# A change to a kernel

A Trainium2 kernel in raw Bass. Each change is traced through the code before it is run; then its result is given, and at the end why.

## The inputs

From the reference program:

~~~python
D_MODEL = 1024
BATCH = 1
SEQ = 512
DEPTH = 2
GRID_W = 64
CTX_LEN = 256
N_MOD = 9
D_FF = 2816
MACARON = 0.5
A_HEADS = 8
QK_NOPE = 64
QK_ROPE = 32
V_DIM = 64
Q_RANK = 384
KV_RANK = 256
A_WIDTH = A_HEADS * V_DIM
ATTN_SCALE = 1.0 / math.sqrt(QK_NOPE + QK_ROPE)
ROPE_BASE = 10000.0
Q_BLOCK = 128
CHUNK = 128
B_GROUPS = 4
B_GROUP_CH = 128
B_WIDTH = B_GROUPS * B_GROUP_CH
OFF_KV = Q_RANK
OFF_KR = Q_RANK + KV_RANK
OFF_B = OFF_KR + QK_ROPE
IN_E = OFF_B + 2 * B_WIDTH
CONV_W = 31
LN_EPS = 1e-5
RMS_EPS = 1e-6
ALPHA = (2 * DEPTH) ** 0.25
BETA = (8 * DEPTH) ** -0.25
N_EVEN = (DEPTH + 1) // 2
N_ODD = DEPTH // 2
_first_inputs = first_inputs
_narrow_inputs = first_inputs
DEPTH_2 = 1
GLA_HEADS = 4
GLA_DK = 128
GLA_DV = 128
GLA_RANK = 16
GLA_TAU = 16.0
GLA_CHUNK = 16
DIL_PATTERNS = ((128, 1), (512, 4), (2048, 16))
DIL_GROUPS = 3
DIL_HEADS = 4
DIL_DH = 128
DIL_BLOCK = 128
N_GROUPS = 4
EXPERTS_PER_GROUP = 8
N_EXPERTS = N_GROUPS * EXPERTS_PER_GROUP
TOP_K = 2
def setup_inputs(seed=0):
    out = dict(first_inputs(seed))
    for name, value in second_inputs(seed + 1).items():
        if name != "x":
            out[name + "_2"] = value
    return out
def setup_inputs(seed=0):
    import zlib
    import numpy as np
    out = dict(_drawn_inputs(seed))
    spreads = {}
    factors = {'gla_out_norm_g_2': 3.579,
     'dil_q_norm_g_2': 8.0,
     'dil_k_norm_g_2': 8.0,
     'b_branch_gate_2': 8.0,
     'b_router_group_2': 6.793,
     'b_router_expert_2': 6.36,
     'norm2_g_2': 2.827}
    for name, (base, spread) in spreads.items():
        noise = np.random.default_rng([zlib.crc32(name.encode()), seed]).standard_normal(out[name].shape)
        drawn = base * np.exp(spread * noise) if base else spread * noise
        out[name] = jnp.asarray(drawn.astype(out[name].dtype))
    for name, factor in factors.items():
        out[name] = (out[name] * factor).astype(out[name].dtype)
    return out
~~~

## The kernel

This version passes the check below. Parts that the changes do not touch are left out, as marked.

~~~python
import math
from contextlib import ExitStack
import concourse.bass as bass
from concourse import mybir
P = 128
ACT = mybir.ActivationFunctionType
ALU = mybir.AluOpType
AXX = mybir.AxisListType.X
F32 = mybir.dt.float32
F32R = mybir.dt.float32r
U32 = mybir.dt.uint32
I32 = mybir.dt.int32
D = 1024
KD = D // P
S = 512
C = 256
T0 = S + C
ST = S // P
# ... lines 19 to 38 left out
EXPERTS = 32
# ... lines 40 to 224 left out
        at = (1 - r % 2) * D + (r // 2) * 256 + i * 512
# ... lines 226 to 261 left out
        sb = lambda n, shape, dt=F32: st.enter_context(nc.sbuf_tensor(n, shape, dt))
# ... lines 263 to 398 left out
        for at, width in halves:
# ... lines 400 to 429 left out
        sb = lambda n, shape, dt: st.enter_context(nc.sbuf_tensor(f"{name}_{n}", shape, dt))
# ... lines 431 to 685 left out
        sb = lambda n: st.enter_context(k.nc.sbuf_tensor(f"{name}_{n}", [P, KD], F32))
        self.k, self.ledger, self.gain, self.shift, self.source = k, ledger, *columns, k.X
        self.h_hi, self.h_lo = operand
        self.R, self.ssq, self.sq, self.z = bufs
# ... lines 690 to 733 left out
        R = self.R[:, self.half(u)]
# ... lines 735 to 737 left out
        self.inc(act.activation(R, R, ACT.Exp, scale=-0.5), "root", u)
# ... lines 739 to 775 left out
        at = self.half(u)
# ... lines 777 to 856 left out
        at = self.half(u)
# ... lines 858 to 898 left out
        at = self.half(u)
# ... lines 900 to 980 left out
        bank = (Y if c >= n else U if c % 2 else G)
# ... lines 982 to 1106 left out
        before = sum(extras_of(n, self.extra)[:c])
# ... lines 1108 to 1416 left out
        at = SLOT * (2, 0, 1)[c]
# ... lines 1418 to 1487 left out
    def __init__(self, nb, gate, order, bank, following, first=0, done=None, free=(4, 6), sums=(3, 4, 1), adds=None):
        self.nb, self.gate, self.order, self.bank, self.following, self.first = nb, gate, order, bank, following, first
# ... lines 1490 to 1625 left out
        self.nb, self.following, self.after, self.order = nb, following, after, [list(range(KD))] * 2
# ... lines 1627 to 1660 left out
        nb, after = self.nb, self.after
# ... lines 1662 to 1684 left out
        sb = lambda n, shape, dt=F32: st.enter_context(nc.sbuf_tensor(f"trunk_{n}", shape, dt))
# ... lines 1686 to 1693 left out
        at = [W.taken]
# ... lines 1695 to 1707 left out
        n11.idle.update(mean=5, lo=(4, 0))
# ... lines 1709 to 1868 left out
    before = k.X[:, 0, 0:T] if m == 1 else k.x_sum[:, 0:T]
# ... lines 1870 to 1875 left out
        sb = lambda n, shape: st.enter_context(k.nc.sbuf_tensor(f"n00_{n}", shape, F32))
        self.k, self.segments, self.z, self.idx = k, segments, z, idx
        self.sq, self.ssq, self.R = *squares, sb("rstd", [P, T0])
# ... lines 1879 to 1892 left out
        for at, n in halves:
# ... lines 1894 to 1919 left out
        for i, (which, at, n, kk) in enumerate(self.steps()):
# ... lines 1921 to 1950 left out
        which, at, n, kk = self.steps()[i]
# ... lines 1952 to 1956 left out
        for i, (which, at, n, kk) in enumerate(self.steps()):
# ... lines 1958 to 1974 left out
        sb = lambda n, shape: st.enter_context(k.nc.sbuf_tensor(f"{name}_{n}", shape, F32R))
# ... lines 1976 to 2067 left out
        x_hi, x_lo, at = self.rhs[source]
# ... lines 2069 to 2278 left out
        sb = lambda n, shape: st.enter_context(nc.sbuf_tensor(n, shape, F32))
# ... lines 2280 to 2372 left out
        sb = lambda n, shape: outer.enter_context(nc.sbuf_tensor(n, shape, F32))
# ... lines 2374 to 2380 left out
def even_heads(k, QT, KT, V, AB, CQ, CKV, KR, UT, VT, WS, BS, rope, swap, loaded):
    nc, a = k.nc, k.a
    QUAD = HEADS // 2
    with ExitStack() as st:
        sb = lambda n, shape: st.enter_context(nc.sbuf_tensor(n, shape, F32))
# ... lines 2386 to 2475 left out
def latent_attention(k, QT, KT, V, AB, P_hi, P_lo):
# ... lines 2477 to 2479 left out
    with ExitStack() as st:
        sb = lambda n, shape: st.enter_context(nc.sbuf_tensor(n, shape, F32))
# ... lines 2482 to 2484 left out
        s_sc, s_mx, s_nm, s_exp, s_ri, s_pa, s_pd, s_t, s_hi, s_lo, s_pv, s_low, s_o = (
# ... lines 2486 to 2493 left out
        def _(pe):
# ... lines 2495 to 2501 left out
            def turn(n):
# ... lines 2503 to 2512 left out
                ins.then_inc(s_t, 1)
# ... lines 2514 to 2582 left out
        def _(act):
            def expo(n):
                act.wait_ge(s_nm, n + 1)
                if n >= 8:
                    act.wait_ge(s_t, NK * ((n - 4) // 4))
# ... lines 2588 to 2593 left out
            def high(n):
                kt = n % NK
                act.wait_ge(s_t, n + 1)
# ... lines 2597 to 2622 left out
        R, OG = (room[:, at:at + GH * S].rearrange("p (h t) -> p h t", h=GH) for at in (0, GH * S))
# ... lines 2624 to 2657 left out
        self.before = {g: sb(f"decay_before_in_{g}", [P, N]) for g in self.LEVELS}
# ... lines 2659 to 2688 left out
        sb = lambda n, shape: st.enter_context(nc.sbuf_tensor(n, shape, F32))
# ... lines 2690 to 2813 left out
        sb = lambda n, shape: st.enter_context(nc.sbuf_tensor(f"gs_{n}", shape, F32))
# ... lines 2815 to 2940 left out
        sb = lambda n, shape: st.enter_context(nc.sbuf_tensor(n, shape, F32))
# ... lines 2942 to 3017 left out
def dilated_scores(k, dil, shared, OA):
# ... lines 3019 to 3024 left out
    with ExitStack() as st:
        sb = lambda n, shape: st.enter_context(nc.sbuf_tensor(n, shape, F32))
# ... lines 3027 to 3030 left out
        s_root, s_rq, s_sc, s_bias, s_nm, s_exp, s_ri, s_p, s_t, s_c, s_o, s_oc = (
# ... lines 3032 to 3043 left out
        def _(pe):
# ... lines 3045 to 3055 left out
            def turn(n, c):
# ... lines 3057 to 3064 left out
                ins.then_inc(s_t, 1)
# ... lines 3066 to 3091 left out
        def _(dve):
# ... lines 3093 to 3095 left out
            def score(n):
# ... lines 3097 to 3100 left out
                if n >= 3:
                    dve.wait_ge(s_t, first_lump[n - 2])
# ... lines 3103 to 3122 left out
        def _(act):
# ... lines 3124 to 3134 left out
            def copies(n):
# ... lines 3136 to 3138 left out
                for c in range(lumps[t]):
                    w = min(4, len(tiles[t]) - 4 * c) * P
                    act.wait_ge(s_t, first_lump[n] + c + 1)
# ... lines 3142 to 3156 left out
                if n + 2 < N:
                    expo(n + 2)
                if n:
                    copy_out(n - 1)
            copy_out(N - 1)
def merge_branches(k, OG, OA, MX):
    nc = k.nc
    b = norm_columns(k, "b_branch_gate_2")
    with ExitStack() as st:
        sb = lambda n, shape: st.enter_context(nc.sbuf_tensor(n, shape, F32))
        G, t1 = sb("branch_gates", [P, 2, 2, S]), sb("branch_tmp", [P, 2, S])
        parts = Parts(k, st, "merge", (OG, GH), (OA, GH), loaded=k.h_dram)
        jobs, gate_job = [], {}
        def weigh(s, dve, m, x, value, gate):
            if x == 0:
                return dve.tensor_tensor(MX[:, m, :], value, gate, ALU.mult)
            s.link(dve, dve.tensor_tensor(t1[:, m % 2, :], value, gate, ALU.mult))
            return dve.tensor_tensor(MX[:, m, :], t1[:, m % 2, :], MX[:, m, :], ALU.add)
        for x in range(2):
            w = parts.chunk(GH)
            for m in range(2):
                def keep(dve, bank, s, m=m, x=x):
                    return dve.tensor_copy(G[:, m, x, :], bank[:, 0:S])
                jobs.append(Job(parts.product(w, m, 1 + x, first=m == 0), dve=keep, chunk=w))
        for x in range(2):
            w = parts.chunk()
            for m in range(2):
                def gate_in_bank(act, bank, s, m=m, x=x):
                    return act.activation(bank[:, 0:S], bank[:, 0:S], ACT.Sigmoid, bias=b(KD * x + m))
                def gated(dve, bank, s, m=m, x=x):
                    return weigh(s, dve, m, x, bank[:, 0:S], G[:, m, x, :])
                jobs.append(Job(parts.product(w, m, first=m == 0 and x == 0), act=gate_in_bank, dve=gated, chunk=w))
        for c in range(1, 4):
            pair = (2 * c, 2 * c + 1)
            for x in range(2):
                w = parts.chunk()
                for m in pair:
                    def gate(act, bank, s, m=m, x=x):
                        act.wait_ge(s.dve, 4 * (m // 2) + m % 2 + 2 * x + 1)
                        return act.activation(G[:, m % 2, x, :], bank[:, 0:S], ACT.Sigmoid, bias=b(KD * x + m))
                    gate_job[m, x] = len(jobs)
                    jobs.append(Job(parts.product(w, m % 2), act=gate, chunk=w))
            for x in range(2):
                w = parts.chunk(GH)
                for m in pair:
                    def mix(dve, bank, s, m=m, x=x):
                        dve.wait_ge(s.act, s.acts_before(gate_job[m, x]))
                        return weigh(s, dve, m, x, bank[:, 0:S], G[:, m % 2, x, :])
                    jobs.append(Job(parts.product(w, m % 2, 1 + x), dve=mix, chunk=w))
        product_stage(k, "merge", jobs, used=[0], parts=parts, tiles_first=GH, ahead=15, behind=5)
EMPTY = 1 << 15
def mixture(k, MX, out):
    nc, a = k.nc, k.a
    k.rows_dram = nc.dram_tensor("normed_rows", (S, D), F32).ap()
    k.slots_dram = nc.dram_tensor("slots_tokens", (P, ROUNDS * QUADS * SETS), U32).ap()
    k.expert_out = nc.dram_tensor("expert_outputs", (2 * S, D), F32).ap()
    k.gates_dram = nc.dram_tensor("chosen_gates", (2 * S, 1), F32).ap()
    with ExitStack() as st:
        sb = lambda n, shape, dt=F32: st.enter_context(nc.sbuf_tensor(n, shape, dt))
# ... lines 3216 to 3228 stand in the diff
        base = k.weights.taken
        k.raw = [room[:, c, :] for c in (8, 9)] + [k.weights.ring[:, (base + c) % SLOTS, :] for c in range(SLOTS)] + \
            [room[:, c, :] for c in range(8)] + [to_rows(MX)[:, SLOT * c:SLOT * c + SLOT] for c in (0, 1)]
        k.raw_landed = [k.sem(f"ex_raw_landed{c}") for c in range(ROOM)]
        k.gathered = [k.sem(f"ex_gathered{i}") for i in range(SETS)]
        project_and_route(k, MX, XR, HR, operands, slot_rows, chances, pairs, ids, tokens)
        experts(k, XR, HR, last_rows, slot_rows, chances, pairs, ids, tokens, gates, out)
QUADS, QUAD, SETS, ROUNDS = EXPERTS // 4, 4, 3, 6
NB = ROUNDS * SETS
PHASES, ROOM = 6, 16
CHUNKS = PHASES * QUAD
def load_expert_chunk(k, sp, u, c, first):
    f, j = divmod(c, QUAD)
    if f >= 4:
        src = k.a["w_down_2"][0].rearrange("e (p k) n -> p e k n", p=P)[:, span(first + j, 1), 2 * (f % 2):2 * (f % 2) + 2, :]
    else:
        w = k.a["w_gate_2" if f < 2 else "w_up_2"][0]
        src = w.rearrange("e (p k) n -> p e k n", p=P)[:, span(first + j, 1), 4 * (f % 2):4 * (f % 2) + 4, :]
    slot = (CHUNKS * u + c) % ROOM
    sp.dma_start(k.raw[slot], src.rearrange("p e k n -> p (e k n)")).then_inc(k.raw_landed[slot], 16)
def project_and_route(k, MX, XR, HR, operands, slot_rows, chances, pairs, ids, tokens):
    nc, a, W = k.nc, k.a, k.weights
    gain = norm_columns(k, "norm2_g_2")
    LG = NG + EXPERTS
    with ExitStack() as st:
        sb = lambda n, shape, dt=F32: st.enter_context(nc.sbuf_tensor(n, shape, dt))
        x_hi, x_lo = (operands[:, at:at + 2, :].rearrange("p a (b t) -> p (a b) t", b=4) for at in (0, 2))
        w_hi, w_lo = operands[:, 4:6, :], operands[:, 6:8, :]
        WR, BR = sb("rt_w_router", [P, KD, LG]), sb("rt_b_router", [P, LG])
        before, eid, gid = sb("rt_before", [P, P]), sb("rt_expert_ids", [P, EXPERTS]), sb("rt_gid", [P, EXPERTS])
        LT, lg = sb("rt_logits_t", [P, S]), sb("rt_logits", [P, ST, LG])
        rstd = sb("rt_rstd", [P, ST])
        GL, EL = sb("rt_group_logits", [P, ST, EG]), sb("rt_expert_logits", [P, ST, EXPERTS])
        top, topi, gi = sb("rt_top", [P, ST, 8]), sb("rt_topi", [P, ST, 8], U32), sb("rt_group", [P, ST, 8], U32)
        gtop, gif = sb("rt_gtop", [P, ST, 8]), sb("rt_gif", [P, ST])
        neg, eg, (ex, gs) = sb("rt_neg", [P, ST]), sb("rt_eg", [P, ST, NG]), chances
        m1, idf = sb("rt_m1", [P, ST, EXPERTS]), sb("rt_idf", [P, 2, ST])
        hot, both, sel = sb("rt_hot", [P, 2, ST, EXPERTS]), sb("rt_both", [P, ST, EXPERTS]), sb("rt_sel", [P, 2, ST, EXPERTS])
        loc, locs, blk = sb("rt_loc", [P, 2 * ST]), sb("rt_loc_in_block", [P, 2 * ST]), sb("rt_block", [P, 2 * ST])
        ge, lt = sb("rt_of_block", [P, 2 * ST, NB]), sb("rt_past", [P, 2 * ST, NB])
        numbers, ends = sb("rt_numbers", [P, NB]), sb("rt_ends", [P, NB])
        first_lane, lanes, quad = sb("rt_first_lane", [P, EXPERTS]), sb("rt_lanes", [P, 2 * ST]), sb("rt_quad", [P, 2 * ST, QUADS])
        lane, idv = sb("rt_lane", [P, P]), sb("rt_id_values", [P, 2 * ST])
        at_slot, first_ids, later_ids = slot_rows
        idsf = sb("rt_ids_f", [P, QUADS * SETS])
        cmax, pf = sb("rt_cmax", [P, 1]), sb("rt_pf", [P, ROUNDS])
        sem = lambda n: k.sem(f"rt_{n}")
        s_whi, s_wlo, s_xhi, s_xlo, s_out, s_add, s_xg, s_sq, s_sum, s_ss, s_var, s_root, s_rt = (
            sem("w_hi"), sem("w_lo"), sem("x_hi"), sem("x_lo"), sem("projected"), sem("added"), sem("gained"), sem("squared"),
            sem("square_sum"), sem("sums"), sem("variance"), sem("log"), sem("root"))
        s_ld, s_lt, s_t, s_ca, s_lg, s_ch, s_act, s_rk, s_rows, s_iota, s_gn, s_slot, s_ids = (
            sem("load"), sem("logits_t"), sem("turned"), sem("rows_copied"), sem("logits"), sem("chain"), sem("act"), sem("ranks"),
            sem("rows"), sem("iota"), sem("gates"), sem("at_slot"), sem("slot_ids"))
        s_count, s_tokens, s_go = sem("count"), sem("tokens"), sem("go")
        block = st.enter_context(nc.Block())
        squares = to_rows(XR).rearrange("p (m t) -> p m t", m=KD)
        bank = lambda m: k.PS[m % 4][:, 0:512]
        LOGITS, LGT = k.PS[0][0:LG, 512:1024], k.PS[3][:, 512:1024]
        BOTH_SUMS = k.PS[1][:, 512:512 + 2 * ST].rearrange("p (x t) -> p t x", x=2)
        SUMS, LAST_SUMS = k.PS[1][:, 512:512 + ST], k.PS[1][:, 512 + ST:512 + 2 * ST]
        TURN = lambda j: k.PS[2][:, 512 * (j % 2):512 * (j % 2) + 512]
        RANK, COUNT = k.PS[0][:, 0:ST * EXPERTS], k.PS[0][:, 512:512 + EXPERTS]
        IDS = k.PS[1][:, 0:QUADS * SETS]
        base = W.taken
        PIECES = 2
        pieces = lambda n: [slice(SLOT * x // PIECES, SLOT * (x + 1) // PIECES) for x in range(PIECES)] if n == 0 else [slice(0, SLOT)]
        @block.sync
        def _(sp):
            sp.dma_start(WR[:, :, 0:NG], rows_of(a["w_router_group_2"][0])).then_inc(s_ld, 16)
            sp.dma_start(WR[:, :, NG:], rows_of(a["w_router_expert_2"][0])).then_inc(s_ld, 16)
            sp.dma_start(BR[:, 0:NG], a["b_router_group_2"].partition_broadcast(P)).then_inc(s_ld, 16)
            sp.dma_start(BR[:, NG:], a["b_router_expert_2"].partition_broadcast(P)).then_inc(s_ld, 16)
            sp.dma_start(before[:], a["k_before"]).then_inc(s_ld, 16)
            sp.dma_start(eid[:], a["k_expert"]).then_inc(s_ld, 16)
            sp.dma_start(gid[:], a["k_group"]).then_inc(s_ld, 16)
            W.ahead(sp, lambda i, r: (s_wlo, SLOTS * i + r + PIECES))
            for c in range(2):
                load_expert_chunk(k, sp, 0, c, 0)
            for c in range(SLOTS):
                sp.wait_ge(s_wlo, c + PIECES)
                load_expert_chunk(k, sp, 0, 2 + c, 0)
            sp.wait_ge(s_out, KD)
            for c in range(6, 8):
                load_expert_chunk(k, sp, 0, c, 0)
# ... lines 3313 to 3319 stand in the diff
        def _(pe):
            def logits(m):
                if m == 0:
                    pe.wait_ge(s_ld, 16 * 7)
                pe.wait_ge(s_xg, m + 1)
                ins = pe.matmul(LOGITS, WR[:, m, :], MX[:, m, :], start=m == 0, stop=m == KD - 1)
                if m == KD - 1:
                    ins.then_inc(s_lg, 1)
            idle_products(k, pe, bank(0), 14)
            for m in range(KD):
                if m:
                    pe.wait_ge(s_wlo, m // 2 + PIECES)
                if m >= 4:
                    pe.wait_ge(s_add, m - 3)
                hi, lo = (wide(w[:, m // 2 % 2, :]) for w in (w_hi, w_lo))
                for kk in range(KD):
                    if m == 0:
                        pe.wait_ge(s_wlo, kk * PIECES // KD + 1)
                        pe.wait_ge(s_xlo, kk + 1)
                    at = slice((m % 2) * P, (m % 2 + 1) * P)
                    ins = split_product(pe, bank(m), hi[:, kk, at], lo[:, kk, at], x_hi[:, kk, :], x_lo[:, kk, :], [(0, S)], kk == 0, kk == KD - 1)
                ins.then_inc(s_out, 1)
                if m:
                    logits(m - 1)
            pe.wait_ge(s_sum, KD - 2)
            for t in range(ST):
                pe.matmul(SUMS[:, t:t + 1], squares[:, 0, t * P:(t + 1) * P], k.ones[:, 0:1], start=True, stop=True)
            logits(KD - 1)
            pe.wait_ge(s_sq, KD)
            for t in range(ST):
                ins = pe.matmul(LAST_SUMS[:, t:t + 1], squares[:, KD - 1, t * P:(t + 1) * P], k.ones[:, 0:1], start=True, stop=True)
            ins.then_inc(s_ss, 1)
            pe.wait_ge(s_lt, 1)
            for t in range(ST):
                ins = pe.transpose(LGT[:, 64 * t:64 * t + LG], LT[0:LG, t * P:(t + 1) * P], k.ident[0:LG, 0:LG])
            ins.then_inc(s_lg, 1)
            for j in range(2 * ST):
                t, half = divmod(j, 2)
                if j >= 2:
                    pe.wait_ge(s_ca, j - 1)
                for c in range(4):
                    ins = pe.transpose(TURN(j)[:, c * P:(c + 1) * P], MX[:, 4 * half + c, t * P:(t + 1) * P], k.ident[:])
                ins.then_inc(s_t, 1)
            pe.wait_ge(s_rk, 1)
            by_tile = lambda x: x.rearrange("p t e -> p (t e)")
            pe.matmul(RANK, before[:], by_tile(both[:]), start=True, stop=False)
            for t in range(ST - 1):
                ins = pe.matmul(RANK[:, EXPERTS * (t + 1):], k.ones[:], both[:, t:t + 1, :].broadcast_to([P, ST - 1 - t, EXPERTS]),
                                start=False, stop=t == ST - 2)
            ins.then_inc(s_rk, 1)
            for t in range(ST):
                ins = pe.matmul(COUNT, k.ones[:], both[:, t, :], start=t == 0, stop=t == ST - 1)
            ins.then_inc(s_count, 1)
            for j in range(2 * ST):
                if j % ST == 0:
                    pe.wait_ge(s_slot, j // ST + 2)
                ins = pe.matmul(IDS, at_slot[:, j, :], first_ids[:, j, :], start=j == 0, stop=j == 2 * ST - 1)
            ins.then_inc(s_ids, 1)
            idle_products(k, pe, bank(3), 2)
        @block.scalar
        def _(act):
# ... lines 3381 to 3395 left out
            for m in range(KD):
                act.wait_ge(s_add, m + 1)
                act.activation(MX[:, m, :], k.X[:, m, 0:S], ACT.Copy, scale=gain(m)).then_inc(s_xg, 1)
# ... lines 3399 to 3406 left out
            for j in range(2 * ST):
                t, half = divmod(j, 2)
                act.wait_ge(s_t, j + 1)
# ... lines 3410 to 3417 left out
        def _(dve):
# ... lines 3419 to 3487 left out
            def slots(out, at, w):
# ... lines 3489 to 3491 left out
                return dve.tensor_tensor(out.rearrange("p j (q b) -> p j q b", q=QUADS), quad[:].unsqueeze(3).broadcast_to([P, 2 * ST, QUADS, w]),
                                         ge[:, :, at].unsqueeze(2).broadcast_to([P, 2 * ST, QUADS, w]), ALU.mult)
            dve.tensor_tensor(locs[:], loc[:], lanes[:], ALU.add)
            link(dve.tensor_tensor(lt[:], by_block(loc[:], NB), ends[:].unsqueeze(1).broadcast_to([P, 2 * ST, NB]), ALU.is_ge))
            link(dve.tensor_reduce(blk[:], lt[:], AXX, ALU.add))
            link(dve.scalar_tensor_tensor(locs[:], blk[:], -float(BLOCK), locs[:], ALU.mult, ALU.add))
            slots(first_ids, 0, SETS).then_inc(s_slot, 1)
            for half in range(2):
                js = slice(half * ST, half * ST + ST)
                dve.tensor_tensor(at_slot[:, js, :], lane[:].unsqueeze(1).broadcast_to([P, ST, P]), locs[:, js].unsqueeze(2).broadcast_to([P, ST, P]),
# ... lines 3502 to 3506 left out
            link(dve.tensor_scalar(cmax[:], cmax[:], float(QUADS // 2), None, ALU.mult))
            link(dve.tensor_copy(pairs[:], cmax[:]))
            dve.wait_ge(s_ids, 1)
            link(dve.tensor_scalar(idsf[:], IDS, 0.0, EMPTY + 1.0, ALU.is_equal, ALU.mult))
            link(dve.scalar_tensor_tensor(idsf[:], IDS, -1.0, idsf[:], ALU.add, ALU.add))
            early = slice(0, QUADS * SETS)
            link(dve.tensor_copy(ids[:, early], idsf[:]))
            dve.tensor_scalar(tokens[:, early], ids[:, early], EMPTY + S - 1, None, ALU.bitwise_and).then_inc(s_tokens, 1)
            link(slots(later_ids, SETS, NB - SETS))
        @block.gpsimd
        def _(pool):
            pool.iota(lane[:], pattern=[[1, P]], base=0, channel_multiplier=0, allow_small_or_imprecise_dtypes=True).then_inc(s_iota, 1)
            pool.iota(idv[:], pattern=[[S, 2], [P, ST]], base=1, channel_multiplier=1, allow_small_or_imprecise_dtypes=True).then_inc(s_iota, 1)
            pool.iota(numbers[:], pattern=[[1, NB]], base=0, channel_multiplier=0, allow_small_or_imprecise_dtypes=True).then_inc(s_iota, 1)
            pool.iota(ends[:], pattern=[[BLOCK, NB]], base=BLOCK, channel_multiplier=0, allow_small_or_imprecise_dtypes=True).then_inc(s_iota, 1)
            pool.iota(first_lane[:], pattern=[[0, QUADS], [BLOCK, QUAD]], base=0, channel_multiplier=0,
# ... lines 3523 to 3536 left out
def experts(k, XR, HR, last_rows, slot_rows, chances, pairs, ids, tokens, gates, out):
    nc = k.nc
    raw, landed = k.raw, k.raw_landed
    with ExitStack() as st:
        sb = lambda n, shape, dt=F32: st.enter_context(nc.sbuf_tensor(n, shape, dt))
        id_now = [sb(f"ids_now{i}", [P, SETS], U32) for i in range(2)]
        quarter_now = [sb(f"quarters_now{i}", [P, QUAD, SETS], U32) for i in range(2)]
        quarters = to_rows(XR)[:, SETS * KD * P:SETS * KD * P + QUAD * ROUNDS * QUADS * SETS].bitcast(U32).rearrange("p (j c) -> p j c", j=QUAD)
        quarter_of = sb("quarter_of", [P, 1])
        quarter_rows = k.rows_dram.rearrange("s (q w) -> (s q) w", q=4)
        id_last, token_last, gate_last = sb("ids_last", [P, SETS], U32), sb("tokens_last", [P, SETS]), sb("gates_last", [P, SETS])
        XG = HR[:, 0:SETS, :]
        XQ = lambda s, j: XG[:, s, D // 4 * j:D // 4 * j + D // 4]
        EVERY_EIGHTH = lambda s, kk: XG[:, s, :].rearrange("p (c b) -> p b c", b=KD)[:, kk, :]
        XT = to_rows(XR)[:, 0:SETS * KD * P].rearrange("p (s k c) -> p s k c", s=SETS, k=KD)
        HE = lambda s: k.X[:, 2 * s:2 * s + 2, S:]
        HT = lambda s: HR[:, SETS, DE * s:DE * s + DE].rearrange("p (a c) -> p a c", a=2) if s < 2 else k.X[:, 6:8, S:]
        block_of = lambda x, f: x[:, f // 2, P * (f % 2):P * (f % 2) + P]
        by_row = lambda x: x.rearrange("p (q a b) -> p a b q", a=2, b=2)
        by_block = lambda x: x.rearrange("p a (b q) -> p a b q", b=2)
        YS = sb("y_slots", [P, SETS, D])
        at_slot, _, later_rows = slot_rows
        ratio, sums = chances
        idsf = sb("later_ids_f", [P, QUADS, NB - SETS])
        LATER = k.PS[1][:, 512:512 + QUADS * (NB - SETS)]
        sem = lambda n: k.sem(f"ex_{n}")
        s_first, s_set, s_xt, s_xc, s_silu, s_he, s_ht, s_hc, s_ya, s_yb = (
            sem("first_half"), sem("set_done"), sem("x_turned"), sem("x_copied"), sem("silu"), sem("hidden"),
            sem("h_turned"), sem("h_copied"), sem("y_left"), sem("y_right"))
        s_xg, s_ys = k.gathered, [sem(f"scattered{i}") for i in range(SETS)]
        s_tok, s_id, s_go, s_xr, s_xra = sem("quarters_now"), sem("ids_now"), sem("go"), sem("x_rows"), sem("x_rows_act")
        s_put, s_spread, s_lane_of, s_quarters = sem("tokens_put_away"), sem("tokens_spread"), sem("quarter_of"), sem("quarters")
        s_y = [sem(f"chosen{t}") for t in range(ST)]
        s_later, s_ids, s_gates, s_ch = sem("later_slots"), sem("later_ids"), sem("gates"), sem("chain")
        s_landed, s_gd, s_gate, s_clear, s_lane, s_token, s_hot = (
            sem("rows_landed"), sem("gates_stored"), sem("gates_last"), sem("last_ids"), sem("lanes"), sem("last_token"), sem("last_hot"))
        s_yhi, s_ylo, s_1, s_2, s_own, s_sum, s_store = (
            sem("y_hi"), sem("y_lo"), sem("first_choice"), sem("second_choice"), sem("last_rows"), sem("sums"), sem("stored"))
        lanes = k.x_sum[:, 0:S]
        chosen = k.expert_out.rearrange("(c t p) d -> p c t d", c=2, p=P)
        taken = lambda t: k.weights.ring[:, t, :].rearrange("p (c d) -> p c d", c=2)
        y_hi = lambda s: last_rows[:, (8, 9, 0)[s], 0:D]
        y_lo = lambda s: last_rows[:, (8, 9, 0)[s], D:2 * D]
        hot = lambda s: last_rows[:, 1, S * s:S * s + S]
        rows = out[0].rearrange("(t p) d -> p t d", p=P)
        OWN = lambda t: k.PS[(3, 0, 1, 2)[t]]
        block = st.enter_context(nc.Block())
        G, U, Y = (lambda s: k.PS[s][:, 0:DE]), (lambda s: k.PS[s][:, DE:]), (lambda s: k.PS[s])
        C = [k.PS[3][:, 0:512], k.PS[3][:, 512:]]
        last_round = lambda eng: eng.value_load(pairs[0:1, 0:1], min_val=0, max_val=(ROUNDS - 1) * QUADS // 2)
        LAST = QUADS // 2 - 1
        of = lambda p, u, per, n: 2 * per * p + per * u + n
        @block.sync
        def _(sp):
            def phase_done(p, u, f):
                if f % 2:
                    sp.wait_ge(s_set, of(p, u, 9, 3 * (f // 2) + 3))
                else:
                    sp.wait_ge(s_first, of(p, u, 3, f // 2 + 1))
            def loads(p, u, phases=PHASES):
                for f in range(phases):
                    phase_done(p, u, f)
                    for j in range(QUAD):
                        if f < 2:
                            load_expert_chunk(k, sp, u, QUAD * (f + 4) + j, 8 * (p % 4) + 4 * u)
                        elif u == 0:
                            load_expert_chunk(k, sp, 1, QUAD * (f - 2) + j, 8 * (p % 4) + 4)
                        else:
# ... lines 3605 to 3615 stand in the diff
                loads(p, 0)
                loads(p, 1)
            for i in range(1, LAST):
                loads(first + i, 0)
                loads(first + i, 1)
            loads(n, 0)
            loads(n, 1, 2)
            phase_done(n, 1, 3)
            sp.wait_ge(s_landed, 1)
            for t in range(ST):
                sp.dma_start(taken(t), chosen[:, :, t, :]).then_inc(s_y[t], 16)
            for t in range(ST):
                sp.wait_ge(s_sum, 2 * t + 2)
                sp.dma_start(rows[:, t, :], XR[:, t, :]).then_inc(s_store, 16)
            sp.wait_ge(s_store, 16 * ST)
        @block.gpsimd
        def _(pool):
            def gather(p, u):
                pool.wait_ge(s_xc, of(p, u, 12, 12))
                b = (u + 1) % 2
                pool.tensor_copy(quarter_now[b][:], quarters[:, :, span(of(p, u, SETS, SETS), SETS)]).then_inc(s_tok, 1)
                pool.wait_ge(s_tok, of(p, u, 1, 1))
                for s in range(SETS):
                    for j in range(QUAD):
                        pool.sem_inc(s_go, 1)
                        pool.indirect_dma_start(out=XQ(s, j), out_offset=None, in_=quarter_rows,
                                                in_offset=bass.IndirectOffsetOnAxis(ap=quarter_now[b][:, j, s:s + 1], axis=0),
                                                bounds_check=4 * S - 1, oob_is_err=False).then_inc(s_xg[s], 16)
            def scatter(p, u):
                for s in range(SETS):
                    pool.wait_ge(s_ys[s], of(p, u, 16, 16))
                pool.tensor_copy(id_now[u][:], ids[:, span(of(p, u, SETS, 0), SETS)]).then_inc(s_id, 1)
                pool.wait_ge(s_id, of(p, u, 1, 1))
                for s in range(SETS):
                    pool.wait_ge(s_ya, of(p, u, SETS, SETS + s + 1))
                    pool.wait_ge(s_yb, of(p, u, SETS, SETS + s + 1))
                    pool.sem_inc(s_go, 1)
                    pool.indirect_dma_start(out=k.expert_out, out_offset=bass.IndirectOffsetOnAxis(ap=id_now[u][:, s:s + 1], axis=0),
                                            in_=YS[:, s, :], in_offset=None, bounds_check=2 * S - 1, oob_is_err=False).then_inc(s_ys[s], 16)
            for s in range(1, SETS):
                pool.sem_inc(s_go, 1)
                gather_rows(k, pool, HR, tokens, s)
            first = last_round(pool)
            n = first + LAST
            for q in range(4):
                pool.memset(quarter_of[32 * q:32 * q + 32, :], float(q)).then_inc(s_lane_of, 1)
            pool.wait_ge(s_lane_of, 4)
            pool.wait_ge(s_ids, 1)
            pool.tensor_copy(id_last[:], ids[:, span(of(n, 1, SETS, 0), SETS)]).then_inc(s_clear, 1)
            pool.memset(gate_last[:], 0.0).then_inc(s_clear, 1)
            pool.memset(YS[:], 0.0).then_inc(s_clear, 1)
            pool.iota(lanes, pattern=[[1, S]], base=0, channel_multiplier=0, allow_small_or_imprecise_dtypes=True).then_inc(s_lane, 1)
            pool.wait_ge(s_clear, 3)
            for s in range(SETS):
                pool.sem_inc(s_go, 1)
                pool.indirect_dma_start(out=k.expert_out, out_offset=bass.IndirectOffsetOnAxis(ap=id_last[:, s:s + 1], axis=0),
                                        in_=YS[:, s, :], in_offset=None, bounds_check=2 * S - 1, oob_is_err=False).then_inc(s_ys[s], 16)
            pool.wait_ge(s_gd, 16)
            for s in range(SETS):
# ... lines 3675 to 3693 left out
        def _(act):
            act.sem_inc(s_ya, SETS)
            act.wait_ge(s_ids, 1)
# ... lines 3697 to 3742 left out
                unit(first + i, 0)
                unit(first + i, 1)
            unit(n, 0)
            unit(n, 1, last=True)
        @block.vector
        def _(dve):
            dve.sem_inc(s_yb, SETS)
            def x_out(i):
                dve.wait_ge(s_xt, i + 1)
                s, half = divmod(i, 2)
                dve.tensor_copy(XT[:, s, 4 * half:4 * half + 4, :].rearrange("p k c -> p (k c)"), C[(i + 1) % 2]).then_inc(s_xc, 2)
            def turn_quarters(s, p, u):
                dve.wait_ge(s_set, of(p, u, 9, 3 + s + 1))
                dve.wait_ge(s_xg[s], of(p, u, 64, 64 + 16))
                for j in range(QUAD):
                    dve.transpose(XT[:, s, :, BLOCK * j:BLOCK * (j + 1)], XQ(s, j).rearrange("p (c k) -> p k c", k=KD)).then_inc(s_xc, 1)
            def hidden(s, p, u):
                dve.wait_ge(s_silu, of(p, u, SETS, s + 1))
                dve.wait_ge(s_set, of(p, u, 9, 3 + s + 1))
                dve.tensor_tensor(by_block(HE(s)), by_block(HE(s)), by_row(U(s)), ALU.mult).then_inc(s_he, 1)
            def rows_right(s, p, u):
                dve.wait_ge(s_set, of(p, u, 9, 6 + s + 1))
                dve.wait_ge(s_ys[s], of(p, u, 16, 16))
                dve.tensor_copy(YS[:, s, 512:], Y(s)[:, 512:]).then_inc(s_yb, 1)
            def rows_lo(s):
                for half in range(2):
                    at = slice(512 * half, 512 * half + 512)
                    dve.wait_ge(s_yhi, 2 * s + half + 1)
                    dve.scalar_tensor_tensor(y_lo(s)[:, at], Y(s)[:, at], gate_last[:, s:s + 1], y_hi(s)[:, at].bitcast(F32), ALU.mult,
                                             ALU.subtract).then_inc(s_ylo, 1)
            def add_chosen(t):
                dve.wait_ge(s_xra, 2 * t + 2)
                dve.wait_ge(s_y[t], 16)
                for c, done in ((0, s_1), (1, s_2)):
                    if c:
                        dve.wait_ge(s_1, t + 1)
                    dve.scalar_tensor_tensor(XR[:, t, :], taken(t)[:, c, :], gates[:, c, t:t + 1], XR[:, t, :], ALU.mult, ALU.add).then_inc(done, 1)
            def unit(p, u, last=False):
                for s in range(SETS):
                    hidden(s, p, u)
                if not last:
                    for s in range(SETS):
                        turn_quarters(s, p, u)
                    for s in range(SETS):
                        rows_right(s, p, u)
            n = [0]
            link = lambda ins: chained(dve, s_ch, n, ins)
            def later_ids():
                by_quad = lambda x: x.rearrange("p (r q s) -> p q r s", r=ROUNDS, q=QUADS)[:, :, 1:, :]
                dve.wait_ge(s_later, 1)
                found = LATER.rearrange("p (q b) -> p q b", q=QUADS)
                link(dve.tensor_scalar(idsf[:], found, 0.0, EMPTY + 1.0, ALU.is_equal, ALU.mult))
                link(dve.scalar_tensor_tensor(idsf[:], found, -1.0, idsf[:], ALU.add, ALU.add))
                link(dve.tensor_copy(by_quad(ids[:]), idsf[:].rearrange("p q (r s) -> p q r s", s=SETS)))
                rest = slice(QUADS * SETS, QUADS * NB)
                dve.tensor_scalar(tokens[:, rest], ids[:, rest], EMPTY + S - 1, None, ALU.bitwise_and).then_inc(s_ids, 1)
            def chosen_gates():
                link(dve.reciprocal(sums[:], sums[:]))
                link(dve.tensor_scalar(gates[:, 0, :], ratio[:], 1.0, None, ALU.add))
# ... lines 3802 to 3812 stand in the diff
            dve.tensor_scalar(quarters, quarters, 4.0, quarter_of[:], ALU.mult, ALU.add).then_inc(s_quarters, 1)
            first = last_round(dve)
            n = first + LAST
            with dve.Fori(0, first + 1) as p:
                unit(p, 0)
                unit(p, 1)
            for i in range(1, LAST):
                unit(first + i, 0)
                unit(first + i, 1)
            unit(n, 0)
            dve.wait_ge(s_ids, 1)
            dve.wait_ge(s_gates, 1)
            dve.tensor_copy(token_last[:], tokens[:, span(of(n, 1, SETS, 0), SETS)]).then_inc(s_token, 1)
            unit(n, 1, last=True)
            dve.wait_ge(s_lane, 1)
            dve.wait_ge(s_token, 1)
            for s in range(SETS):
                dve.tensor_scalar(hot(s), lanes, token_last[:, s:s + 1], None, ALU.is_equal).then_inc(s_hot, 1)
            add_chosen(0)
            add_chosen(1)
            rows_lo(0)
            add_chosen(2)
            rows_lo(1)
            add_chosen(3)
            rows_lo(2)
            for t in range(ST):
                dve.wait_ge(s_2, t + 1)
                for half in range(2):
                    at = slice(512 * half, 512 * half + 512)
                    dve.wait_ge(s_own, 2 * t + half + 1)
                    dve.tensor_tensor(XR[:, t, at], OWN(t)[:, at], XR[:, t, at], ALU.add).then_inc(s_sum, 1)
        @block.tensor
        def _(pe):
            def turn_x(i):
                s, half = divmod(i, 2)
                pe.wait_ge(s_xg[s], 16)
                for c in range(4):
                    ins = pe.transpose(C[(i + 1) % 2][:, c * P:(c + 1) * P], EVERY_EIGHTH(s, 4 * half + c), k.ident[:])
                ins.then_inc(s_xt, 1)
            def turn_rows(j):
                t, half = divmod(j, 2)
                for c in range(4):
                    ins = pe.transpose(C[(j + 1) % 2][:, c * P:(c + 1) * P], k.X[:, 4 * half + c, t * P:(t + 1) * P], k.ident[:])
                ins.then_inc(s_xr, 1)
            def turn_h(s, p, u):
                pe.wait_ge(s_he, of(p, u, SETS, s + 1))
                for f in range(4):
                    ins = pe.transpose(C[s % 2][:, f * P:(f + 1) * P], block_of(HE(s), f), k.ident[:])
                ins.then_inc(s_ht, 1)
            def side_by_side(out, s, x, f, u, at, start, stop):
                for j in range(QUAD):
                    lanes = slice(BLOCK * j, BLOCK * (j + 1))
                    ins = pe.matmul(out[lanes], x[:, lanes], raw[(CHUNKS * u + QUAD * f + j) % ROOM][:, at:at + 512], start=start, stop=stop)
                return ins
            def phase(f, s, p, u):
                if s == 0:
                    for j in range(QUAD):
                        n = CHUNKS * u + QUAD * f + j
                        pe.wait_ge(landed[n % ROOM], 48 * p + 16 * (n // ROOM + 1))
                if f < 4:
                    for i in range(4):
                        kk = 4 * (f % 2) + i
                        ins = side_by_side(G(s) if f < 2 else U(s), s, XT[:, s, kk, :], f, u, 512 * i, kk == 0, kk == KD - 1)
                else:
                    for i in range(2):
                        ff = 2 * (f % 2) + i
                        for half in range(2):
                            ins = side_by_side(Y(s)[:, 512 * half:512 * half + 512], s, block_of(HT(s), ff), f, u, 1024 * i + 512 * half, ff == 0, ff == 3)
                if f % 2:
                    ins.then_inc(s_set, 1)
                elif s == SETS - 1:
                    ins.then_inc(s_first, 1)
            def unit(p, u, last=False):
                for s in range(SETS):
                    pe.wait_ge(s_xc, of(p, u, 12, 4 * (s + 1)))
                    pe.wait_ge(s_ya, of(p, u, SETS, s + 1))
                    phase(0, s, p, u)
# ... lines 3890 to 3895 stand in the diff
                phase(3, 1, p, u)
                turn_h(0, p, u)
                phase(3, 2, p, u)
                turn_h(1, p, u)
                def between(j):
                    if last:
                        if j >= 2:
                            pe.wait_ge(s_xra, j - 1)
                        turn_rows(j)
                pe.wait_ge(s_hc, of(p, u, SETS, 1))
                phase(4, 0, p, u)
                turn_h(2, p, u)
                pe.wait_ge(s_hc, of(p, u, SETS, 2))
                between(0)
                phase(4, 1, p, u)
                pe.wait_ge(s_hc, of(p, u, SETS, 3))
                between(1)
                between(2)
                phase(4, 2, p, u)
                between(3)
                between(4)
                phase(5, 0, p, u)
                between(5)
                between(6)
                phase(5, 1, p, u)
                between(7)
                phase(5, 2, p, u)
            def own(t, sets):
                for half in range(2):
                    at = slice(512 * half, 512 * half + 512)
                    for s in sets:
                        if t in (0, 3):
                            pe.wait_ge(s_ylo, 2 * s + half + 1)
                        for part in (y_hi, y_lo):
                            ins = pe.matmul(OWN(t)[:, at], hot(s)[:, t * P:(t + 1) * P], part(s)[:, at], start=s == 0 and part is y_hi,
                                            stop=s == SETS - 1 and part is y_lo)
                    if SETS - 1 in sets:
                        ins.then_inc(s_own, 1)
# ... lines 3934 to 3944 stand in the diff
                unit(p, 0)
                unit(p, 1)
            for i in range(1, LAST):
                unit(first + i, 0)
                unit(first + i, 1)
            unit(n, 0)
            unit(n, 1, last=True)
            pe.wait_ge(s_hot, SETS)
            pe.wait_ge(s_xra, 2 * ST)
            for t in range(3):
                own(t, (0, 1))
            for t in range(3):
                own(t, (2,))
            own(3, (0, 1, 2))
def norm_columns(k, name, base=0):
    return lambda kk: k.col[:, COLUMN[name] + base + kk:COLUMN[name] + base + kk + 1]
def stop_here(k):
    with k.nc.Block() as block:
        @block.sync
        def _(sp):
            for s in range(SLOTS):
                sp.wait_ge(k.weights.landed[s], 16 * ((k.weights.issued - s + SLOTS - 1) // SLOTS))
def build(nc, a, out, stop=None):
    k = Core()
    k.nc, k.a, k.stage_sems = nc, a, []
    flat = lambda ap, pat: ap.rearrange(pat, p=P)
    k.flat = {
        "c": flat(a["c"], "o (k p) -> (o k) p"), "c_ctx": flat(a["c_ctx"], "(k p) -> k p"),
        "b_mod": flat(a["b_mod"], "l (k p) -> (l k) p"),
        "ln_g": flat(a["ln_g"], "l s (k p) -> (l s k) p"), "ln_b": flat(a["ln_b"], "l s (k p) -> (l s k) p"),
        "o_w_dw": flat(a["o_w_dw"], "o w (k p) -> (o w k) p"),
        "dil_q_norm_g_2": a["dil_q_norm_g_2"][0], "dil_k_norm_g_2": a["dil_k_norm_g_2"][0],
    }
    for name, _ in VECTORS:
        if name not in k.flat:
            k.flat[name] = flat(a[name], "o (k p) -> (o k) p")
    with ExitStack() as st:
        sb = lambda n, shape, dt=F32: st.enter_context(nc.sbuf_tensor(n, shape, dt))
        k.ident, k.ones = sb("ident", [P, P]), sb("ones", [P, P])
        k.fold = sb("fold", [P, BLOCK])
        k.rms_eps = sb("rms_eps", [P, 1])
        k.col = sb("col", [P, COL_TILES * P])
        k.mod = [sb(f"mod{l}", [P, 2, 72]) for l in range(2)]
        k.b_mod = lambda l: k.col[:, COLUMN["b_mod"] + 72 * l:COLUMN["b_mod"] + 72 * l + 72]
        k.cond = sb("cond", [P, 2, KD])
        k.cond2 = sb("conv_bias", [P, KD])
        k.X = sb("X", [P, KD, T0])
        k.x_sum = sb("x_sum", [P, T0])
        ring = sb("weight_ring", [P, SLOTS, SLOT])
        k.PS = [st.enter_context(nc.psum_tensor(f"banks{i}", [P, 1024], F32)) for i in range(4)]
        landed = [st.enter_context(nc.semaphore(f"weights_landed{i}")) for i in range(SLOTS)]
        k.weights = WeightRing(ring, landed)
        plan_weights(k)
        LAT = [(0, 0, S)]
        BOTH = [(0, 0, S), (1, S, C)]
        with ExitStack() as first:
            cond32 = first.enter_context(nc.sbuf_tensor("ada_cond", [P, KD, BLOCK], F32))
            gate_rows = first.enter_context(nc.sbuf_tensor("ada_gate_rows", [P, 512], F32))
# ... lines 4003 to 4062 left out
~~~

## The check

Each version is built for the chip and then run in the instruction-level simulator with its race detector on. The run must end, and the outputs must be finite and agree with the reference within bounds. A version can fail by a data race, a semaphore race, a deadlock, NaN or inf, wrong values, a read of memory that it has not written, or a refusal by the build. The simulator fills memory that was never written with NaN and refuses most reads of bytes that still belong to an earlier tile. The race detector takes semaphore waits and drains, with what follows from them, as order. Queue order serves between TensorE's matmuls and transposes, except in the row-tile case below; on another engine it does not order a compute instruction's write after an earlier compute instruction's read, whatever the distance. It also counts as data races, when nothing orders them, two engines on one PSUM bank and 32-partition quadrant, reads included; two matmuls from different row tiles of one tiling mode into one bank and quadrant; and two Pool instructions in which different Q7 cores both read or both write the same 16 partitions, the cores being counted from each operand's start partition. A wait on an engine's compute instruction covers its earlier compute instructions. Most reads of SBUF or PSUM bytes last written under another tensor's name are refused, padding included.

## Change 1, to the kernel above

~~~diff
--- before.py
+++ after.py
@@ -3216,13 +3216,13 @@
         XR = sb("x_rows", [P, ST, D])
         gates, chances = sb("gates", [P, 2, ST]), (sb("chosen_ratio", [P, ST]), sb("group_sums", [P, ST]))
         pairs = sb("pairs", [P, 1], I32)
+        first_ids = sb("first_ids", [P, 2 * ST, QUADS * SETS], F32R)
         HR = sb("rt_h_rows", [P, ST, D])
         ids, tokens = sb("slot_ids", [P, ROUNDS * QUADS * SETS], U32), sb("slot_tokens", [P, ROUNDS * QUADS * SETS], U32)
         with ExitStack() as early:
             operands = early.enter_context(nc.sbuf_tensor("so_operands", [P, 8, SLOT], F32R))
-            slot_rows = (operands[:, 4, 0:2 * ST * P].rearrange("p (j l) -> p j l", l=P),
-                         *(operands[:, 5, 2 * ST * QUADS * at:2 * ST * QUADS * to].rearrange("p (j c) -> p j c", j=2 * ST)
-                           for at, to in ((0, SETS), (SETS, NB))))
+            slot_rows = (operands[:, 7, 0:2 * ST * P].rearrange("p (j l) -> p j l", l=P), first_ids,
+                         operands[:, 7, 2 * ST * P:2 * ST * (P + QUADS * (NB - SETS))].rearrange("p (j c) -> p j c", j=2 * ST))
         with ExitStack() as late:
             last_rows = late.enter_context(nc.sbuf_tensor("last_rows", [P, 10, SLOT], F32R))
         room = sb("expert_room", [P, 10, SLOT])
@@ -3313,7 +3313,10 @@
             for t in range(ST):
                 sp.wait_ge(s_ca, 2 * t + 2)
                 sp.dma_start(k.rows_dram[t * P:(t + 1) * P, :], HR[:, t, :]).then_inc(s_rows, 16)
-            for c in range(8, 10):
+            for c in range(8, 13):
+                load_expert_chunk(k, sp, 0, c, 0)
+            sp.wait_ge(s_t, 2 * ST)
+            for c in (14, 15):
                 load_expert_chunk(k, sp, 0, c, 0)
             sp.wait_ge(s_rows, 16 * ST)
         @block.tensor
@@ -3605,11 +3608,8 @@
                             load_expert_chunk(k, sp, 0, QUAD * (f - 2) + j, 8 * ((p + 1) % 4))
             first = last_round(sp)
             n = first + LAST
-            for s in range(SETS):
-                sp.wait_ge(s_xg[s], 16)
             sp.wait_ge(s_later, 1)
-            for c in range(10, ROOM):
-                load_expert_chunk(k, sp, 0, c, 0)
+            load_expert_chunk(k, sp, 0, 13, 0)
             sp.wait_ge(s_gates, 1)
             sp.dma_start(k.gates_dram.rearrange("(c t p) o -> p c (t o)", c=2, p=P), gates[:], allow_slow_non_contiguous=True).then_inc(s_gd, 16)
             with sp.Fori(0, first + 1) as p:
@@ -3802,11 +3802,9 @@
                 link(dve.reciprocal(gates[:, 0, :], gates[:, 0, :]))
                 link(dve.tensor_tensor(gates[:, 0, :], gates[:, 0, :], sums[:], ALU.mult))
                 dve.tensor_tensor(gates[:, 1, :], gates[:, 0, :], ratio[:], ALU.mult).then_inc(s_gates, 1)
-            x_out(0)
-            x_out(1)
+            for i in range(6):
+                x_out(i)
             later_ids()
-            for i in range(2, 6):
-                x_out(i)
             chosen_gates()
             dve.wait_ge(s_lane_of, 4)
             dve.wait_ge(s_spread, 256)
@@ -3890,6 +3888,8 @@
                 for s in range(SETS):
                     phase(1, s, p, u)
                 for s in range(SETS):
+                    if s == 1:
+                        pe.wait_ge(s_ids, 1)
                     pe.wait_ge(s_yb, of(p, u, SETS, s + 1))
                     phase(2, s, p, u)
                 phase(3, 0, p, u)
@@ -3934,11 +3934,10 @@
             for i in range(6):
                 if i >= 2:
                     pe.wait_ge(s_xc, 2 * i - 2)
-                if i == 2:
-                    for j in range(2 * ST):
-                        ins = pe.matmul(LATER, at_slot[:, j, :], later_rows[:, j, :], start=j == 0, stop=j == 2 * ST - 1)
-                    ins.then_inc(s_later, 1)
                 turn_x(i)
+            for j in range(2 * ST):
+                ins = pe.matmul(LATER, at_slot[:, j, :], later_rows[:, j, :], start=j == 0, stop=j == 2 * ST - 1)
+            ins.then_inc(s_later, 1)
             first = last_round(pe)
             n = first + LAST
             with pe.Fori(0, first + 1) as p:
~~~

### Trace

1. Hunks in order.
 - mixture: new tensor `first_ids` [P, 8, 24] F32R; `at_slot` moves from operands slot 4, and the later rows from slot 5, to slot 7.
 - project_and_route, sync: loads 8 to 12 instead of 8 and 9, then a wait on `s_t`, then loads 14 and 15.
 - experts, sync: three `s_xg` waits go, and loads 10 to 15 shrink to load 13.
 - experts, vector: `x_out(0..5)` run together, then `later_ids()`.
 - PE unit: wait `s_ids >= 1` before phase 2 of s = 1.
 - PE prologue: the LATER product moves behind all six `turn_x`.

2. Shapes of the new views. With ST = 4, SETS = 3, QUADS = 8, NB = 18, `operands[:, 7, 0:2 * ST * P]` is 8 × 128 = 1024 elements. The second view runs from 1024 to 8 × (128 + 8 × 15) = 1984, which gives [P, 8, 120]. A gate chunk of 4 × 512 gives SLOT = 2048, so both fit without overlap. The tuple still holds three items, as `at_slot, first_ids, later_ids = slot_rows` expects. All three stay F32R, so both operands of the IDS and LATER products keep one dtype. The 120 and 24 moving columns fit one PSUM bank.

3. `slots(first_ids, ...)` calls `out.rearrange` on what is now a tensor and not a slice of one. Does that build? The printed code mostly writes `[:]` before a rearrange. The description of access allows `tensor.rearrange`, but the body of the handle class is not printed. A small doubt remains here.

4. Space. `first_ids` adds 8 × 24 × 4 = 768 bytes. The large tensors in experts: X 24576, x_sum 3072, ring 32768, room 81920, HR and XR 32768, the tensor under MX 17344, YS 12288, together 204736. Ident and ones add 1024, fold 128, mod 1152, ids and tokens 1152, `first_ids` 768: 208960. Small tensors such as `idsf` (480) and `quarter_now` (96) bring about 900 more, near 209900. The Trainium skill on SBUF gives about 208 KiB usable, leaving near 3 KiB for `col`, whose COL_TILES is not printed. The total cannot be fully formed, and nothing printed shows an overflow.

5. Which bytes do the moved loads hit? `k.raw` is room 8, 9, then SLOTS ring slots, room 0 to 7, then two MX pieces. Sixteen entries give SLOTS = 4. So chunk 8 is room 2, 9 is room 3, 10 to 12 are room 4 to 6, 13 is room 7, and 14 and 15 are MX. Room follows the closed `early` and `late` contexts, so room i lies on operands slot i.

6. Are room 4 to 6 free in project_and_route? They carry w_hi[0], w_hi[1] and w_lo[0]. The sync queue has passed `sp.wait_ge(s_out, KD)`, which is the m = 7 product, hence all PE reads of both. PE itself waited `s_wlo` up to 7 // 2 + 2 = 5, the last low part, whose making follows from w_hi. The old tenants of slots 4 and 5, `at_slot` and the id rows, have left. Slots 4 to 6 have no printed user after that.

7. Slot 7 is w_lo[1], last read at m = 7. The vector writes of `at_slot` come after ranks that depend on logits, which follow the s_out adds; so they come after that read. Load 13 into room 7 waits for `s_later`, raised by the last of eight LATER products, and those products read both views. IDS read `at_slot` earlier on the same engine. The bytes are last written under operands when LATER reads them, because loads 10 to 12 cover other slots.

8. MX loads 14 and 15 wait `s_t >= 2 * ST` = 8. The eight turns j = 0..7 each raise it once, and they read every MX block. Logits reads come earlier on PE. The ACT writes of MX were awaited by PE through `s_xg`. The split of x for the product was awaited through `s_xlo`. No later printed reader of MX exists other than the experts' raw slots. Covered.

9. Does the sync queue stall anything? `s_t` needs PE and the row copies only, none of which depends on loads 14 and 15. The stores to rows_dram are issued before them, and the closing `s_rows` wait stands.

10. The removed `s_xg` waits in experts: did they guard anything? Sync touches HR nowhere in its prologue, and raw slots never lie on HR. `s_later` now follows `turn_x(5)`, which itself waits `s_xg[2]`, so the order even survives.

11. Landing counts. PE wants 16 per slot for chunks 0 to 15 of u = 0 at p = 0, and each of them is loaded once: 0 to 7 as before, 8 to 12, 14, 15, then 13. Phase 3 needs slots 12 to 15. The loop's first load into slot 8 comes after phase_done for f = 2, so counts on one semaphore stay separated.

12. LATER is `k.PS[1][:, 512:632]`, the bank of U(1). Previously the vector read it between x_out calls, with PE held by `s_xc`. Now `s_xc` = 12 says nothing about it. What orders phase 2 of s = 1 after the reads? PE waits `s_ids >= 1`, raised by the last instruction of `later_ids`, behind both chained reads of `found`. G(1) is the other bank, so phases 0 and 1 of s = 1 do not collide with the reads; phase 2 of s = 0 writes PS[0]. The wait repeats in the Fori bodies at a value that stays at 1, raised once.

13. C banks. `turn_x(i)` with i = 2..5 waits `s_xc` 2, 4, 6, 8, so the bank two turns back has been copied. `turn_h(0)` comes after phase 0 waited for 12, all six copies.

14. Deadlock. The vector goes x_out 0..5 on `s_xt`, then `s_later`. PE needs only `s_xc` 8 and 16 on each `s_xg` before LATER, so it reaches it. Then `s_ids` releases ACT, Pool and PE. Sync passes `s_later`, issues 13, waits `s_gates` from `chosen_gates`. PE in phase 2 waits only on `s_ids`, already behind `s_later`. No cycle is printed; ACT lines 3697 to 3742 are left out, but its shown wait is `s_ids`.

15. Other effects of a later `later_ids`: it writes ids columns from r = 1 on and tokens from 24 on, while the early gathers use the first columns. `x_out` writes XT in XR 0:3072; quarters lie at 3072 to 3648. `last_round` reads `pairs`, finished in the earlier stage.

16. Weighing. The riskiest new access is the U(1) write after the late read of LATER, closed by `pe.wait_ge(s_ids, 1)`; next come the MX loads, closed by `sp.wait_ge(s_t, 2 * ST)`. The residual doubts are the build of `out.rearrange` and space. The forecast is that the check should be passed.

Verdict before the run: it passes the check (chance of passing: 85 in 100).

### Result

The version passed the check. It also gave the right result on a Trainium2 chip.

## Why change 1 passed

A near version failed with a data race:

~~~text
PsumBankConflict: PSUM bank conflict (core 0): PE WRITE(banks1) and the earlier DVE READ(banks1) both use PSUM bank 3, partitions 0-31, and nothing orders them: the earlier instruction is DVE instruction #2711 and engine PE is only synchronized with DVE instructions through #2709.
[cut]
~~~

From that version to this one:

~~~diff
--- before.py
+++ after.py
@@ -3889,4 +3889,6 @@
                     phase(1, s, p, u)
                 for s in range(SETS):
+                    if s == 1:
+                        pe.wait_ge(s_ids, 1)
                     pe.wait_ge(s_yb, of(p, u, SETS, s + 1))
                     phase(2, s, p, u)
~~~

The riskiest place is the PSUM bank that holds `LATER`, `k.PS[1][:, 512:512 + QUADS * (NB - SETS)]`. The same columns are the `U` output of set 1, since `U` is `k.PS[s][:, DE:]`. The change puts the `LATER` product behind all six `turn_x`, and `later_ids()` behind all six `x_out`. Before, PE's wait on `s_xc` for the last copies also covered the vector reads of `found`, because `later_ids()` stood ahead of those copies. Now the copies come first, so `s_xc` says nothing about those reads.

The line that replaces that order is `pe.wait_ge(s_ids, 1)` at `s == 1`, just before phase 2 writes `U(1)`. `s_ids` is raised by the last instruction of `later_ids()`, which follows both reads of `found` through the chain.

The near version lacks only these two lines. Its message names a PE write and an earlier DVE read, both in `banks1`, bank 3, with PE synchronized through DVE #2709 while the read is #2711. The read is the second of the two of `found` in `later_ids()`. The rule, that two engines on one bank and quadrant need an order, comes from the check and the Trainium skill's PSUM page.

The trace in hindsight. Step 12 decided it: it asked what orders phase 2 of set 1 after the vector reads and closed on `pe.wait_ge(s_ids, 1)`, the line whose absence the near run punishes. One clause is false: step 14 says that PE in phase 2 waits only on `s_ids`, but it also waits on `s_yb` and, at `s == 0`, on `landed`. In the first unit these close no cycle, since the vector raises `s_yb` by `SETS` at its start and chunks 8 to 11 are loaded in the earlier stage. Step 6 rested partly on left-out lines ("no printed user after that"), as did steps 7 and 8 for the writers of `at_slot` and readers of MX, and step 14 for ACT. Steps 3 and 4 left open the `out.rearrange` call and the space total with `COL_TILES` unprinted; the result settles both: the version builds and fits.

To carry over. When a read of a PSUM bank is moved behind the copies whose semaphore used to cover it, find the next access to that bank by another engine and check that it waits, directly or through other engines, on the read itself or on a later compute instruction or drain of the reading engine.
